# A change to a kernel

A Trainium2 kernel in raw Bass. Each change is traced through the code before it is run; then its result is given, and at the end why.

## The inputs

From the reference program:

~~~python
D_MODEL = 1024
BATCH = 1
SEQ = 256
DEPTH = 2
POOL_WINDOWS = (2, 4, 8, 16)
POOL_GROUP = 128
POOL_WIDTH = POOL_GROUP * len(POOL_WINDOWS)
ATTN_HEADS = 8
HEAD_DIM = 64
ATTN_WIDTH = ATTN_HEADS * HEAD_DIM
MOBA_BLOCK = 256
MOBA_TOPK = 3
Q_CHUNK = 64
RNN_BLOCKS = 10
RNN_BLOCK = 128
RNN_WIDTH = RNN_BLOCKS * RNN_BLOCK
RNN_CONV = 4
RG_C = 8.0
D_FF = 2816
FFN_CONV = 3
EPS = 1e-6
NEG_INF = -1e30
N_EVEN = (DEPTH + 1) // 2
N_ODD = DEPTH // 2
PLE_DIM = 256
Q_BLOCK = 128
MLA_HEADS = 8
MLA_Q_RANK = 256
MLA_KV_RANK = 128
MLA_NOPE = 64
MLA_ROPE = 32
MLA_V = 64
ROPE_THETA = 10000.0
DIFF_HEADS = 4
DIFF_QK = 64
DIFF_V = 128
WIN_HEADS = 8
WIN_KV_HEADS = 2
WIN_GROUP = WIN_HEADS // WIN_KV_HEADS
WIN_HEAD_DIM = 64
WINDOW = 128
N_ALIBI = DIFF_HEADS + WIN_HEADS
N_BRANCH = 3
BRANCH_WIDTH = 512
CONV_WIDTH = 3
IN_COLS = sum(IN_SPLITS)
_drawn_inputs = setup_inputs
def setup_inputs(seed=0):
    out = dict(first_inputs(seed))
    for name, value in second_inputs(seed + 1).items():
        if name != "x":
            out[name + "_2"] = value
    return out
def setup_inputs(seed=0):
    import zlib
    import numpy as np
    out = dict(_drawn_inputs(seed))
    spreads = {}
    factors = {'pa_q_gain': 4.505,
     'pa_k_gain': 4.939,
     'rg_b_a': 8.0,
     'rg_b_x': 8.0,
     'ffn_conv_b': 3.988,
     'g_q_lora_2': 8.0,
     'g_kv_lora_2': 8.0,
     'g_mla_q_2': 8.0,
     'g_mla_k_2': 8.0,
     'g_diff_q_2': 3.311,
     'g_diff_k_2': 3.445,
     'lam_q1_2': 9.197,
     'lam_q2_2': 8.0,
     'lam_k2_2': 5.05,
     'g_diff_out_2': 3.131,
     'g_win_q_2': 8.0,
     'g_win_k_2': 8.0,
     'conv_b_2': 5.702,
     'g_ple_2': 2.692,
     'g_ple_in_2': 7.198}
    for name, (base, spread) in spreads.items():
        noise = np.random.default_rng([zlib.crc32(name.encode()), seed]).standard_normal(out[name].shape)
        drawn = base * np.exp(spread * noise) if base else spread * noise
        out[name] = jnp.asarray(drawn.astype(out[name].dtype))
    for name, factor in factors.items():
        out[name] = (out[name] * factor).astype(out[name].dtype)
    return out
~~~

## The kernel

This version passes the check below. Parts that the changes do not touch are left out, as marked.

~~~python
from contextlib import ExitStack
import concourse.bass as bass
from concourse import mybir
ALU = mybir.AluOpType
ACT = mybir.ActivationFunctionType
AX = mybir.AxisListType
F32 = mybir.dt.float32
F32R = mybir.dt.float32r
I32 = mybir.dt.int32
P = 128
S = 256
D = 1024
DT = D // P
# ... lines 14 to 37 left out
def kind(stage):
    return stage.rstrip("01") if stage != "pa" else "pa"
def unit_bases():
    at, out = 0, {}
# ... lines 42 to 55 left out
    at, out = 0, {}
# ... lines 57 to 60 left out
def build(nc, W, XT, CON, CON0, VEC, PW, RW, PE_T, POSR, POSC, LAM, OUT, stages=STAGES):
# ... lines 62 to 65 left out
    with ExitStack() as ctx:
# ... lines 67 to 70 left out
        bank = [ctx.enter_context(nc.psum_tensor(f"bank{i}", [P, 512], F32)) for i in range(8)]
        raw = sb("raw", [P, NRAW, UW])
        w_hi = sb("w_hi", [P, NW, UW], F32R)
        esink = sb("esink", [P, 8, 2])
        w_lo = sb("w_lo", [P, NW, UW], F32R)
        x = sb("x", [P, DT, S])
        hf = sb("hf", [P, DT, S])
        sq = sb("sq", [P, DT, S])
        crs = sb("crs", [P, 3, S])
# ... lines 80 to 90 left out
        qk = sb("qk", [P, 25, S])
        val = sb("val", [P, 9 * S])
        lg = sb("lg", [P, 2, 512])
        pt = sb("pt", [P, 2, 512])
# ... lines 95 to 99 left out
        sums = sb("sums", [P, 24, 2])
        nsink = small[:, 1:9]
        rec = sb("rec", [P, 4, 2])
        dtmp = crs[:, 0].rearrange("p (a n) -> p a n", a=2)
# ... lines 104 to 107 left out
        hr = (crs[:, 0], crs[:, 1], lg[:, 1, 0:S])
# ... lines 109 to 119 left out
        def c_(name):
            a, w = con_at[name]
            return con[:, a:a + w]
# ... lines 123 to 127 left out
        names = """con_in gain_in vec_in pos_in pa_in pool_in rg_in pe_in out_done
            setup geo_trig geo_ready lam_exp rgc_act rgc_ready
            pick_in spread_in mask_in picked hi_done lo_done w_used
            x_up sq_ready sq_sum st_done rms_done rinv_done hhi_done h_ready scaled
            acc_done br_up mg_up ple_ev h2hi h2_ready
# ... lines 133 to 138 stand in the diff
            emb_ev est_sum est_done erms pehi pe_ready
            first_hi first_lo second_hi second_lo
            act_chain dve_chain pool_chain""".split()
        sems = {n: sem(n) for n in names}
# ... lines 143 to 145 left out
        def plus(c, i, k):
            return c if i is None else i * k + c
# ... lines 148 to 165 left out
        hys = [s for s in used if kind(s) == "hy"]
        atts = [s for s in used if kind(s) in ("pa", "hy")]
        ffs = [s for s in used if kind(s) in ("ffn", "hf")]
        ffs_hf = [s for s in used if kind(s) == "hf"]
        causals = [s for s in used if kind(s) == "ffn"]
        ples = [s for s in used if kind(s) == "ple"]
        def ff_base(s):
            return B[s] + (kind(s) == "hf")
        def stored(n):
            if "pa" in used and B["pa"] <= n < B["pa"] + UNITS["pa"]:
                return first + B["pa"] + PA_ORDER[n - B["pa"]]
            for a in ffs:
                u = n - ff_base(a)
                if kind(a) == "hf" and -1 <= u <= 32:
# ... lines 180 to 184 left out
            if "rg" in used and B["rg"] <= n < B["rg"] + UNITS["rg"]:
                return first + B["rg"] + RG_STORED.index(RG_ORDER[n - B["rg"]])
            for a in hys:
# ... lines 188 to 190 left out
        def scaled_before(s):
            return sum(SCALED[kind(a)] for a in used[:used.index(s)])
# ... lines 193 to 196 left out
        def parts_late(s, step):
            return kind(s) == "hf" or step == FF_STEPS - 1
        LAST = {"pa": [11], "ffn": [32], "rg": [14], "hf": [0, 33], "hy": [26, 28, 30, 34], "ple": [3]}
        gemms = [(s, j) for s in used for j in range(len(LAST[kind(s)]))]
        def ples_of(s):
            return ffs_hf.index(s)
        def acc_ready(eng, s, j, b):
            if b < 3:
                eng.wait_ge(sems["acc_done"], 3 * gemms.index((s, j)) + b + 1)
            else:
                eng.wait_ge(sems["w_used"], B[s] + LAST[kind(s)][j] + 1)
        def acc_free(eng, s, j, b):
            i = gemms.index((s, j))
            if i:
                ps, pj = gemms[i - 1]
                if kind(s) == "hf" and j:
# ... lines 213 to 215 left out
                elif kind(ps) == "hy" and pj < 3:
                    eng.wait_ge(sems["br_up"], 12 * hys.index(ps) + 4 * pj + b + 1)
                elif kind(ps) == "ple":
                    eng.wait_ge(sems["ple_ev"], 4 * ples.index(ps) + b + 1)
                else:
# ... lines 221 to 227 stand in the diff
            return slice(qt * S, (qt + 1) * S)
        def turned(s, qt, kt):
            at = P * (qt + kt) if kind(s) == "pa" else kt * S + qt * P
            return slice(at, at + P)
        def tiles_of(s, qt):
            return range(qt + 1) if kind(s) == "pa" else range(2)
        def total(s, what):
            n = 0
            for a in atts:
                if a == s:
                    break
                n += PLAN[kind(a)][what]
            return n
        def spread_bank(s, k):
# ... lines 242 to 245 left out
            return bank[2 + (total(s, "pairs") + k) % 4]
        def group_turns(s):
            return 4 if kind(s) == "pa" else 10
        def group_of(s, e):
            return bank[e % 4] if e < group_turns(s) else bank[(total(s, "groups") + e) % 2]
        def group_ready(eng, s, e):
# ... lines 252 to 254 left out
            elif e in (7, 8, 10, 11, 12):
                eng.wait_ge(sems["grp_done"], total(s, "parts") + {7: 1, 8: 2, 10: 3, 11: 4, 12: 5}[e])
            else:
                eng.wait_ge(sems["w_used"], ub + {9: 7, 13: 8, 14: 9, 15: 10, 16: 11, 17: 12}.get(e, e - 5) + 1)
        def scale_no(s, e):
            es = [0, 1, 2, 3] if kind(s) == "pa" else [0, 1, 2, 3, 4, 5, 6, 14, 15]
            return scaled_before(s) + es.index(e) + 1 if e in es else None
        def att_maps(s):
            out = []
            if kind(s) == "pa":
                for h in range(8):
                    p = 64 * (h % 2)
                    out.append(dict(q=[(h // 2, p, 64)], k=[(4 + h // 2, p, 64)], dist="causal", slope=2.0 ** -(h + 1),
                                    v=("pa", h), g=h // 4, slot=h % 4, w=64, sink=None, col=h))
                return out
            al = [2.0 ** (-8.0 * (i + 1) / 12) for i in range(12)]
            for h, m in ((0, 0), (1, 0), (0, 1), (1, 1), (2, 0), (3, 0), (2, 1), (3, 1)):
                t, p = 2 * m + h // 2, 64 * (h % 2)
                out.append(dict(q=[(t, p, 64)], k=[(4 + t, p, 64)], dist="plain", slope=al[8 + h],
                                v=("diff", h), g=h, slot=m, w=128, sink=None, col=2 * h + m))
# ... lines 275 to 286 stand in the diff
            o, w = {"pa": ((h // 4) * 512 + kt * 256 + (h % 4) * 64, 64),
                    "diff": ((h // 2) * 512 + kt * 256 + (h % 2) * 128, 128),
                    "mla": (1024 + kt * 512 + h * 64, 64), "win": (2048 + kt * 128 + h * 64, 64)}[which]
            return val[:, o:o + w]
        def ended(s, i):
            ms = att_maps(s)
# ... lines 293 to 299 stand in the diff
            return both[::-1] if kind(s) == "pa" else both
        def use_no(s, what):
            n = total(s, "maps") + total(s, "opairs")
            for i in range(PLAN[kind(s)]["maps"] + 1):
                for u in uses(s, i):
# ... lines 305 to 310 stand in the diff
            return pair(hf, p) if p < 4 else pair(qk, p - 4)
        cq = ot[:].rearrange("p a (b n) -> p (a b) n", b=2)
        block = ctx.enter_context(nc.Block())
        @block.sync
        def _(sp):
# ... lines 316 to 329 left out
            for n in range(NRAW, N_UNITS):
                sp.wait_ge(sems["lo_done"], n - NRAW + 1)
                sp.dma_start(raw[:, n % NRAW], W[stored(n)]).then_inc(raw_in[n % NRAW], 16)
                if n == NRAW:
                    for g in range(4):
                        rows = slice(32 * g, 32 * g + 32)
# ... lines 336 to 340 left out
                elif n == NRAW + 1:
# ... lines 342 to 344 left out
                elif n == NRAW + 2:
                    sp.dma_start(posr, POSR.broadcast_to([P, S])).then_inc(sems["pos_in"], 16)
                    sp.dma_start(posc, POSC).then_inc(sems["pos_in"], 16)
                    sp.dma_start(lamv, LAM.broadcast_to([P, 8 * 64])).then_inc(sems["pos_in"], 16)
# ... lines 349 to 356 left out
        def _(act):
            state = {"split": 2}
            link = Chain(act, "act_chain")
            def split(n0, i=None):
# ... lines 361 to 363 left out
                nc.scalar.activation(w_hi[:, n0 % NW], raw[:, n0 % NRAW], ACT.Copy).then_inc(sems["hi_done"], 1)
# ... lines 365 to 382 left out
            def norm(s, between=None):
# ... lines 384 to 389 left out
                else:
                    nc.scalar.activation(odr[:, 0, 0:1], eps, ACT.Copy)
                    act.wait_ge(first_in, 16)
                    nc.scalar.activation(w_hi[:, 0, 0:UW // 2], raw[:, 0, 0:UW // 2], ACT.Copy).then_inc(sems["first_hi"], 1)
# ... lines 394 to 397 left out
                    nc.scalar.activation(w_hi[:, 0, UW // 2:], raw[:, 0, UW // 2:], ACT.Copy).then_inc(sems["hi_done"], 1)
# ... lines 399 to 401 left out
                    nc.scalar.activation(w_hi[:, 1, 0:UW // 2], raw[:, 1, 0:UW // 2], ACT.Copy).then_inc(sems["second_hi"], 1)
                    act.wait_ge(raw_in[1], 16)
                    nc.scalar.activation(w_hi[:, 1, UW // 2:], raw[:, 1, UW // 2:], ACT.Copy).then_inc(sems["hi_done"], 1)
# ... lines 405 to 417 left out
            def ffn(s):
# ... lines 419 to 421 left out
                T = qk[:, 0:4, :]
# ... lines 423 to 428 left out
                def step(s0, i=None):
# ... lines 430 to 463 left out
                    nc.scalar.activation(pair(y_hi[:, y_slot(s0)], 0), pair(qk, 3), ACT.Copy).then_inc(sems["yhi"], 1)
# ... lines 465 to 490 left out
            def evacuate(s, e, dst, square=None, src=slice(0, 512)):
# ... lines 492 to 501 left out
                if square is not None:
                    last = nc.scalar.activation(square, b[:, src], ACT.Square)
                last.then_inc(sems["in_ev"], 1)
            def token_values(s, e, o, src=0, w=256):
# ... lines 506 to 508 left out
                for kt in range(2):
                    last = nc.scalar.activation(val[:, o + kt * w:o + (kt + 1) * w], b[:, src + kt * w:src + (kt + 1) * w],
                                                ACT.Copy, scale=rinv_t[:, S + kt:S + kt + 1])
                return last
            def set_slot(s, k):
                q = total(s, "pairs") + k
# ... lines 515 to 517 left out
            def set_root(s, j, dim, count):
                act.wait_ge(sems["hst_mm"], total(s, "pairs") + count)
                half = slice((j == 2) * S, (j == 2) * S + S)
                nc.scalar.activation(hr[j], bank[6][:, half], ACT.Sqrt, bias=eps, scale=1.0 / dim)\
                    .then_inc(sems["hroot"], 1)
            def turn(s, u):
                n = use_no(s, u)
                act.wait_ge(sems["pt_done"], n + 1)
                src = bank[6 + n % 2][:]
                if u[0] == "map":
                    w = 3 * P if kind(s) == "pa" else 4 * P
                    nc.scalar.activation(pt[:, u[1] % 2, 0:w], src[:, 0:w], ACT.Copy).then_inc(sems["pt_ev"], 1)
                elif kind(s) == "hy" and u[1] < 2:
                    nc.scalar.activation(ot_tiles(s, u[1]), src, ACT.Copy, scale=v_(f"g_dout{s[-1]}"))\
                        .then_inc(sems["pt_ev"], 1)
                else:
                    nc.scalar.activation(ot_tiles(s, u[1]), src, ACT.Copy).then_inc(sems["pt_ev"], 1)
            def softmax(s, i):
                m, n = att_maps(s)[i], total(s, "maps") + i
                act.wait_ge(sems["lp_done"], n + 1)
                for qt in range(2):
                    p = lg[:, i % 2, q_keys(s, qt)]
                    if m["dist"]:
                        src, sc = p, -1.0
                    else:
                        src, sc = bank[4 + i % 2][:, qt * S:(qt + 1) * S], 1.0
                    if m["sink"] is not None:
                        h = m["sink"]
                        nc.scalar.activation(esink[:, h, qt:qt + 1], v_(f"sink{s[-1]}", h), ACT.Exp,
                                             bias=nm[:, i, qt:qt + 1])
                    last = nc.scalar.activation(p, src, ACT.Exp, bias=nm[:, i, qt:qt + 1], scale=sc,
                                                accum_out=sums[:, m["col"], qt:qt + 1])
# ... lines 550 to 561 stand in the diff
                    if kind(s) == "hy" and i == n - 2:
                        branch_input(s, 0)
                        branch_input(s, 1)
# ... lines 565 to 570 stand in the diff
                                turn(s, u)
                    if i < n and not early and (i or kind(s) == "pa"):
                        softmax(s, i)
                    if kind(s) == "pa" and i == 7:
                        pooled(s, 0)
                    if kind(s) == "hy" and i == 9:
                        act.wait_ge(sems["od_ss"], hys.index(s) + 1)
                        nc.scalar.activation(odr[:], odss[:], ACT.Sqrt, bias=eps, scale=1.0 / 128)\
                            .then_inc(sems["od_root"], 1)
                    if kind(s) == "pa" and i == 5:
                        turn(s, ("pair", 0))
                        act.wait_ge(sems["pt_ev"], use_no(s, ("pair", 0)) + 1)
                        act.wait_ge(sems["w_used"], B[s] + 8)
                        to_h(s, hf, 2)
                    held = (9, n - 1) if kind(s) == "hy" else (5,)
# ... lines 586 to 589 left out
            def to_h(s, src, j):
                nc.scalar.activation(pair(h_hi, j), pair(src, j), ACT.Copy).then_inc(sems["h2hi"], 1)
            def pooled(s, j):
                act.wait_ge(sems["vec_in"], 16)
                act.wait_ge(sems["pm_done"], j + 1)
                for t in range(2):
                    last = nc.scalar.activation(hf[:, 2 * j + t], bank[4 + j][:, t * S:(t + 1) * S], ACT.Copy,
# ... lines 597 to 599 left out
                to_h(s, hf, j)
            def pa(s):
# ... lines 602 to 616 left out
                turn(s, ("pair", 1))
                act.wait_ge(sems["pt_ev"], use_no(s, ("pair", 1)) + 1)
# ... lines 619 to 626 left out
            def rg(s):
# ... lines 628 to 630 left out
                def scaled(u):
                    act.wait_ge(sems["scaled"], c0 + RG_SCALED.index(u) + 1)
# ... lines 633 to 647 left out
                for k in range(RG_STEPS):
                    hb = lambda t, c: rgh[:, 16 * k + 8 * t + c:16 * k + 8 * t + c + 1]
                    col = lambda v, t: v[:, 2 * k + t:2 * k + t + 1]
# ... lines 651 to 686 left out
            def hy(s):
# ... lines 688 to 693 left out
                for e in (2, 3, 4, 5):
                    after(ub + e)
                    if e == 3:
                        act.wait_ge(sems["cst_done"], 2 * L + 2)
                        for j, (dim, w) in enumerate(((256, 0), (128, 1))):
                            nc.scalar.activation(crs[:, j], bank[6][:, j * S:(j + 1) * S], ACT.Sqrt, bias=eps,
# ... lines 700 to 702 left out
                nc.scalar.activation(y_hi[:, 0].rearrange("p a n -> p (a n)"), ot[:, 0], ACT.Copy)
                nc.scalar.activation(y_hi[:, 1, 0], ot[:, 1, 0:S], ACT.Copy).then_inc(sems["chi"], 1)
# ... lines 705 to 725 left out
                b = bank[(total(s, "groups") + 15) % 2]
                nc.scalar.activation(qk[:, 12], b[:, 0:S], ACT.Copy)
# ... lines 728 to 733 left out
                after(ub + 12)
                attention(s, {2 * j + 1: ub + 13 + j for j in range(12)})
                act.dma_start(val[:, 0:512], PE_T[int(c)]).then_inc(sems["pe_in"], 16)
                act.wait_ge(sems["in_ev"], total(s, "groups") + 30)
                for b in range(3):
                    g = wide[:, 8 * b:8 * b + 8].rearrange("p a n -> p (a n)")
                    nc.scalar.activation(g, g, ACT.Sigmoid).then_inc(sems["sig_done"], 1)
# ... lines 741 to 747 stand in the diff
                for j in range(4):
                    act.wait_ge(sems["mg_up"], 4 * L + j + 1)
                    to_h(s, sq, j)
                after(ub + 30)
                act.wait_ge(sems["pe_in"], 16 * (L + 1))
                nc.scalar.activation(y_hi[:, 1].rearrange("p a n -> p (a n)"), val[:, 0:512], ACT.Copy).then_inc(sems["pehi"], 1)
                for n in range(31, 34):
                    after(ub + n)
            def ple(s):
                L, ub = ples.index(s), B[s]
                norm(s)
                after(ub + 1)
                i = used.index(s) + 1
                for b in range(4):
                    act.wait_ge(sems["scaled"], scaled_before(s) + b + 1)
                    nc.scalar.activation(pair(wide, 8 + b), bank[b][:], ACT.Sigmoid).then_inc(sems["ple_ev"], 1)
                    if i < len(used):
                        if b == 1:
                            after(ub + 2)
                        elif b == 2:
# ... lines 768 to 770 left out
            def hf_(s):
                L = ples_of(s)
                def embedding():
                    for b in range(4):
                        acc_ready(act, s, 0, b)
                        for t in range(2):
                            nc.scalar.activation(wide[:, 2 * b + t], bank[b][:, t * S:(t + 1) * S], ACT.Copy,
# ... lines 778 to 781 left out
                nc.scalar.activation(crs[:, 1], bank[3][:, 0:S], ACT.Sqrt, bias=eps, scale=1.0 / D).then_inc(sems["erms"], 1)
                ffn(s)
            act.wait_ge(sems["setup"], 1)
            for s in used:
# ... lines 786 to 791 left out
                else:
                    {"pa": pa, "rg": rg, "hy": hy, "hf": hf_, "ple": ple}[k](s)
        @block.vector
        def _(dve):
# ... lines 796 to 821 left out
            def norm(s, between=None):
# ... lines 823 to 844 left out
                V.tensor_tensor(sq[:, 0], sq[:, 0], sq[:, 1], ALU.add).then_inc(sems["sq_sum"], 1)
# ... lines 846 to 851 left out
                V.reciprocal(rinv_t[:, 0:w], rinv_t[:, 0:w]).then_inc(sems["rinv_done"], 1)
# ... lines 853 to 860 left out
            def evacuate(s, e, dst):
                group_ready(dve, s, e)
                z = group_of(s, e)[:].rearrange("p (a n) -> p a n", a=2)
                V.tensor_tensor(dst, z, rinv.unsqueeze(1).broadcast_to([P, 2, S]), ALU.mult).then_inc(sems["in_ev"], 1)
# ... lines 865 to 870 left out
            def update(s, j):
                for b in range(4):
                    acc_ready(dve, s, j, b)
                    V.tensor_tensor(pair(x, b), pair(x, b), bank[b][:], ALU.add).then_inc(sems["x_up"], 1)
                    onward(s, b)
            def embedding(s):
# ... lines 877 to 880 left out
                V.tensor_tensor(wide[:, 8], wide[:, 8], wide[:, 9], ALU.add).then_inc(sems["est_sum"], 1)
            def ffn(s):
# ... lines 883 to 885 left out
                T = qk[:, 0:4, :]
# ... lines 887 to 968 left out
            def geometry(part):
                A, K = geo[:, 2], geo[:, 3]
                if part == 0:
# ... lines 972 to 981 left out
                    V.tensor_reduce(lamt[:, 0:4], lamp, AX.X, ALU.add).then_inc(sems["lam_exp"], 1)
# ... lines 983 to 990 left out
                else:
                    V.tensor_tensor(c_("win_mask"), c_("win_mask"), pair(geo, 0), ALU.add)
            def cosines():
                dve.wait_ge(sems["geo_trig"], 2)
                link(V.tensor_tensor(half_sin, half_sin, half_sin, ALU.mult))
                V.tensor_scalar(geo[:, 2], half_sin, -2.0, 1.0, ALU.mult, ALU.add).then_inc(sems["geo_ready"], 1)
                dve.wait_ge(sems["geo_ready"], 1)
                dve.wait_ge(sems["lam_exp"], 2)
                for a in range(2):
                    link(V.tensor_tensor(lamt[:, 8 + a:9 + a], lamt[:, 4 + 2 * a:5 + 2 * a], lamt[:, 5 + 2 * a:6 + 2 * a],
                                         ALU.subtract))
                    link(V.tensor_scalar(lamt[:, 8 + a:9 + a], lamt[:, 8 + a:9 + a], LAM0[a], None, ALU.add))
            def set_scale(s, j):
                dve.wait_ge(sems["hroot"], total(s, "sets") + j + 1)
                V.reciprocal(hr[j], hr[j]).then_inc(sems["hr_ready"], 1)
            def head_norm(s, k, tiles, gains):
                q = total(s, "pairs") + k
# ... lines 1008 to 1012 left out
            def logits(s, i):
                m, n = att_maps(s)[i], total(s, "maps") + i
                dve.wait_ge(sems["s_done"], n + 1)
                src = bank[4 + i % 2]
                if m["dist"]:
                    if i >= 2:
                        dve.wait_ge(sems["pt_done"], use_no(s, ("map", i - 2)) + 1)
                    w = 3 * P if m["dist"] == "causal" else 4 * P
                    d = {"causal": pa_con[:, 0:w], "win": c_("win_mask"),
# ... lines 1022 to 1024 left out
                    if m["dist"] == "causal":
                        for qt in range(2):
                            red = V.tensor_reduce(nm[:, i, qt:qt + 1], lg[:, i % 2, q_keys(s, qt)], AX.X, ALU.min)
                    else:
                        red = V.tensor_reduce(nm[:, i], lg[:, i % 2].rearrange("p (a n) -> p a n", a=2), AX.X, ALU.min)
                    if m["sink"] is not None:
                        link(red)
                        red = V.tensor_scalar(nm[:, i], nm[:, i], nsink[:, m["sink"]:m["sink"] + 1], None, ALU.min)
                else:
                    red = V.tensor_reduce(nm[:, i], src[:].rearrange("p (a n) -> p a n", a=2), AX.X, ALU.max, negate=True)
                red.then_inc(sems["lp_done"], 1)
            def outputs(s, g):
                K, ms = kind(s), att_maps(s)
# ... lines 1038 to 1053 stand in the diff
                        last = V.tensor_tensor(dst[:, q], src[:, q], rec[:, 0:4, q].unsqueeze(2).broadcast_to([P, 4, 64]),
                                               ALU.mult)
                    last.then_inc(sems["o_ev"], 1)
                    return
                h, L = g, hys.index(s)
                link(V.tensor_scalar(rec[:, 1], rec[:, 1], lamt[:, 8 + int(s[-1]):9 + int(s[-1])], None, ALU.mult))
                for q in range(2):
                    last = V.tensor_scalar(dtmp[:, q], O[:, q * S + 128:q * S + 256], rec[:, 1, q:q + 1], None, ALU.mult)
                link(last)
                od = ot[:, h // 2].rearrange("p (q h d) -> p q h d", q=2, h=2)[:, :, h % 2]
                for q in range(2):
                    last = V.scalar_tensor_tensor(out=od[:, q], in0=O[:, q * S:q * S + 128], scalar=rec[:, 0, q:q + 1],
                                                  in1=dtmp[:, q], op0=ALU.mult, op1=ALU.subtract)
                last.then_inc(sems["od_free"], 1)
                dve.wait_ge(sems["od_free"], 4 * L + h + 1)
                for q in range(2):
                    link(V.tensor_tensor(dtmp[:, q], od[:, q], od[:, q], ALU.mult))
# ... lines 1071 to 1076 stand in the diff
                    .then_inc(sems["h2_ready"], 1)
            def attention(s, fillers):
                n = PLAN[kind(s)]["maps"]
                logits(s, 0)
                logits(s, 1)
                if kind(s) == "hy":
# ... lines 1083 to 1088 left out
                    pg = lambda t: v_("pa_gain", t)
                    head_norm(s, 2, (2, 3), (pg(2), pg(3)))
                    head_norm(s, 3, (6, 7), (pg(6), pg(7)))
                    after(B[s] + 4)
# ... lines 1093 to 1098 stand in the diff
                        evacuate(s, *fillers[i][1:])
                    if kind(s) == "pa" and i == 5:
                        low_heads(s, 0, 2)
                    if i + 2 < n:
                        logits(s, i + 2)
                    if kind(s) == "hy" and i == 11:
                        L = hys.index(s)
                        dve.wait_ge(sems["od_root"], L + 1)
                        link(V.reciprocal(odr[:], odr[:]))
                        link(V.tensor_scalar(odr[:], odr[:], 1.0 - LAM0[int(s[-1])], None, ALU.mult))
                        for p in range(2):
                            for q in range(2):
                                o = ot[:, p].rearrange("p (q h d) -> p q h d", q=2, h=2)[:, q]
                                last = V.tensor_tensor(o, o, odr[:, 2 * p:2 * p + 2, q].unsqueeze(2)
                                                       .broadcast_to([P, 2, 128]), ALU.mult)
# ... lines 1114 to 1124 stand in the diff
                for e in range(2):
                    scale_group(s, e)
                    after(ub + e)
                dve.wait_ge(sems["vec_in"], 16)
# ... lines 1129 to 1149 left out
            def rg_constants():
                dve.wait_ge(sems["rgc_act"], 2)
                e, ln, u, msk, t = rgt[:, 1], rgt[:, 2], rgt[:, 3], rgt[:, 4], rgt[:, 5]
                link(V.tensor_scalar(u, e, 1.0, -1.0, ALU.add, ALU.add))
                link(V.tensor_scalar(msk, u, 0.0, None, ALU.is_equal))
                link(V.tensor_tensor(u, u, msk, ALU.add))
                link(V.tensor_tensor(ln, ln, msk, ALU.add))
                link(V.reciprocal(u, u))
# ... lines 1158 to 1160 left out
                link(V.tensor_tensor(t, t, ln, ALU.add))
# ... lines 1162 to 1164 left out
            def rg(s):
                norm(s)
                at = lambda u: B[s] + RG_ORDER.index(u)
                def gate(k):
                    dve.wait_ge(sems["w_used"], at(f"g{k}") + 1)
                    g = qk[:, 2:4] if k % 2 == 0 else qk[:, 22:24]
                    V.tensor_tensor(g, bank[4][:].rearrange("p (a n) -> p a n", a=2),
                                    rinv.unsqueeze(1).broadcast_to([P, 2, S]), ALU.mult).then_inc(sems["scaled"], 1)
# ... lines 1173 to 1186 left out
                def gates(k):
# ... lines 1188 to 1194 left out
                    V.scalar_tensor_tensor(out=pair(qk, 6), in0=pair(qk, 6), scalar=1.0, in1=pair(qk, 4),
                                           op0=ALU.add, op1=ALU.mult).then_inc(sems["rm"], 1)
# ... lines 1197 to 1260 left out
            def low_merged(s, j):
                dve.wait_ge(sems["h2hi"], 4 * atts.index(s) + j + 1)
                V.tensor_tensor(pair(h_lo, j), pair(sq, j), pair(h_hi, j).bitcast(F32), ALU.subtract)\
                    .then_inc(sems["h2_ready"], 1)
            def hy(s):
# ... lines 1266 to 1294 left out
                rotate(crs[:, 2:3], 1, bank[7], 2 * L).then_inc(sems["kro_done"], 1)
# ... lines 1296 to 1307 left out
                dve.wait_ge(sems["bc_done"], total(s, "pairs") + 10)
# ... lines 1309 to 1341 left out
            def ple(s):
# ... lines 1343 to 1346 left out
                for b in range(4):
# ... lines 1348 to 1355 left out
                    V.tensor_tensor(pair(x, b), pair(x, b), pair(wide, 8 + b), ALU.add).then_inc(sems["x_up"], 1)
# ... lines 1357 to 1367 left out
        def _(pool):
# ... lines 1369 to 1386 left out
            def pooling(s):
                pool.wait_ge(sems["pa_in"], 32)
                for half in range(2):
                    pool.wait_ge(sems["in_ev"], total(s, "groups") + 6 + half)
# ... lines 1391 to 1434 left out
        def _(pe):
            T = nc.tensor
# ... lines 1437 to 1530 left out
            def ffn(s):
                f, ub, causal = ffs.index(s), ff_base(s), kind(s) == "ffn"
                def step(s0, i=None):
# ... lines 1534 to 1537 left out
                    if s0:
                        unit(a, i)
                        if s0 >= 2:
                            if causal:
                                pe.wait_ge(sems["cvu"], plus(FF_STEPS * causals.index(s) + s0 - 1, i, 2))
# ... lines 1543 to 1578 left out
            def embedding_sum(s):
                pe.wait_ge(sems["est_sum"], ples_of(s) + 1)
                T.matmul(bank[3][:, 0:S], ones, wide[:, 8], start=True, stop=True).then_inc(sems["est_done"], 1)
# ... lines 1582 to 1598 left out
            def set_stat(s, half, k, pairs, group, before=None):
                if group is not None:
                    pe.wait_ge(sems["in_ev"], total(s, "groups") + group + 1)
# ... lines 1602 to 1609 left out
                m.then_inc(sems["hst_mm"], len(pairs))
# ... lines 1611 to 1615 left out
            def broadcast(s, j, k, pairs):
                q = total(s, "pairs") + k
                pe.wait_ge(sems["hr_ready"], total(s, "sets") + j + 1)
                if kind(s) == "hy" and k >= 10:
                    pe.wait_ge(sems["qk_done"], q)
                    pe.wait_ge(sems["rope_done"], hys.index(s) + 1)
                elif q + len(pairs) > 4:
                    pe.wait_ge(sems["qk_done"], q + len(pairs) - 4)
# ... lines 1624 to 1633 left out
            def broadcast_ropes(s, j, k, half):
                q = total(s, "pairs") + k
                pe.wait_ge(sems["hr_ready"], total(s, "sets") + j + 1)
# ... lines 1637 to 1642 left out
            def scores(s, i):
                ms = att_maps(s)
                for j in (i - 2, i - 1):
                    if j >= 0:
                        pe.wait_ge(sems["lp_done" if ms[j]["dist"] else "exp_done"], total(s, "maps") + j + 1)
                if kind(s) == "pa" and i == 4:
                    pe.wait_ge(sems["qk_done"], total(s, "pairs") + 4)
                n = len(ms[i]["q"])
                for qt in range(2):
                    for a in range(n):
                        for m, b in ((ms[i], bank[4]), (ms[i + 1], bank[5])):
                            (tq, p, w), (tk, _, _) = m["q"][a], m["k"][a]
                            keys = q_keys(s, qt)
                            last = T.matmul(b[:, keys], qk[p:p + w, tq, qt * P:(qt + 1) * P],
                                            qk[p:p + w, tk, 0:keys.stop - keys.start], start=a == 0, stop=a == n - 1)
                            if qt and a == n - 1:
                                last.then_inc(sems["s_done"], 1)
            def transposed(s, u):
                n = use_no(s, u)
                if n >= 2:
                    pe.wait_ge(sems["pt_ev"], n - 1)
                b = bank[6 + n % 2]
                if u[0] == "map":
                    pe.wait_ge(sems["exp_done"], total(s, "maps") + u[1] + 1)
                    src = lg[:, u[1] % 2]
                else:
                    pe.wait_ge(sems["o_ev"], total(s, "opairs") + u[1] + 1)
                    src = ot[:, u[1] % 2]
                for qt in range(2):
                    for kt in range(2):
                        if u[0] == "map":
                            if kt not in tiles_of(s, qt):
                                continue
                            to, at = turned(s, qt, kt), q_keys(s, qt).start + kt * P
                        else:
                            to, at = slice(kt * S + qt * P, kt * S + qt * P + P), qt * S + kt * P
                        m = T.transpose(b[:, to], src[:, at:at + P], c_("ident"))
                m.then_inc(sems["pt_done"], 1)
            def outputs(s, i):
                m = att_maps(s)[i]
                g = total(s, "ogroups") + m["g"]
                if kind(s) == "pa" and i == 0:
                    pe.wait_ge(sems["qk_done"], total(s, "pairs") + 4)
                if kind(s) == "pa" and i == 4:
                    pe.wait_ge(sems["in_ev"], total(s, "groups") + 8)
# ... lines 1688 to 1697 stand in the diff
                    o = b[:, qt * S + m["slot"] * m["w"]:qt * S + (m["slot"] + 1) * m["w"]]
                    for kt in tiles_of(s, qt):
                        last = T.matmul(o, pt[:, i % 2, turned(s, qt, kt)], value(m["v"], kt),
# ... lines 1701 to 1714 stand in the diff
                        transposed(s, u)
            def half_units(s, n0, e0, count):
                def fill(i):
                    if i >= 2 * count:
# ... lines 1719 to 1727 left out
            def pa(s):
                ub = B[s]
                p0, g0 = total(s, "pairs"), total(s, "groups")
# ... lines 1731 to 1742 left out
                set_stat(s, 0, 2, [two(2), two(6)], 3, ("hroot", total(s, "sets") + 1))
# ... lines 1744 to 1754 left out
                a = atts.index(s)
# ... lines 1756 to 1758 left out
                transposed(s, ("map", 0))
# ... lines 1760 to 1771 left out
                def pooled(j):
                    pe.wait_ge(sems["lp_done"], total(s, "maps") + 7 + j)
# ... lines 1774 to 1787 left out
                pe.wait_ge(sems["o_ev"], total(s, "opairs") + 1)
# ... lines 1789 to 1793 left out
                def pair_one():
                    pe.wait_ge(sems["o_ev"], total(s, "opairs") + 2)
# ... lines 1796 to 1803 left out
            def rg(s):
# ... lines 1805 to 1811 left out
                def gate(k):
# ... lines 1813 to 1815 left out
                    pe.wait_ge(sems["scaled"], c0 + RG_SCALED.index(f"g{k - 1}") + 1)
# ... lines 1817 to 1860 left out
            def hy(s):
# ... lines 1862 to 1869 left out
                def latent_sums():
# ... lines 1871 to 1874 left out
                    T.matmul(bank[6][:, S:2 * S], ones, sq[:, 6], start=True, stop=True).then_inc(sems["cst_done"], 1)
# ... lines 1876 to 1879 left out
                T.matmul(bank[7][:, 0:S], c_("perm"), crs[:, 2], start=True, stop=True).then_inc(sems["rope_mm"], 1)
# ... lines 1881 to 1891 left out
                def latent_values(kt):
# ... lines 1893 to 1895 left out
                    m.then_inc(sems["grp_done" if kt == 0 else "w_used"], 1)
# ... lines 1897 to 1907 left out
                set_stat(s, 0, 7, [[((c_("rope"), t, False), t) for t in range(2)]], 9)
# ... lines 1909 to 1911 left out
                set_stat(s, 0, 10, [[((c_("krope"), g, False), 0) for g in (2, 3)]], None, ("krsq", L + 1))
# ... lines 1913 to 1923 left out
                for t in range(2):
                    m = T.matmul(bank[7][:, t * S:(t + 1) * S], c_("perm"), qk[:, 17 + t], start=True, stop=True)
# ... lines 1926 to 1938 left out
                for b in range(3):
                    for j in range(2):
                        p = 2 * b + j
                        pe.wait_ge(sems["b_ready"], 6 * L + p + 1)
# ... lines 1943 to 1952 stand in the diff
                    pe.wait_ge(sems["h2_ready"], 4 * atts.index(s) + j + 1)
                    onto(s, 3, ub + 31 + j, h_parts(j), j == 0, j == 3)
            def ple(s):
# ... lines 1956 to 1960 left out
                onto_last_two(s, 0, ub + 2, [h_parts(2), h_parts(3)], used.index(s) + 1 < len(used))
            for s in used:
                k = kind(s)
                if k in ("ffn", "hf"):
                    ffn(s)
                else:
                    {"pa": pa, "rg": rg, "hy": hy, "ple": ple}[k](s)
def const_table():
    import numpy as np
    at, width = columns(CONSTS)
# ... lines 1971 to 1976 left out
    put("ident", np.eye(P))
# ... lines 1978 to 2133 left out
~~~

## The check

Each version is built for the chip and then run in the instruction-level simulator with its race detector on. The run must end, and the outputs must be finite and agree with the reference within bounds. A version can fail by a data race, a semaphore race, a deadlock, NaN or inf, wrong values, a read of memory that it has not written, or a refusal by the build. The simulator fills memory that was never written with NaN and refuses most reads of bytes that still belong to an earlier tile. The race detector takes semaphore waits and drains, with what follows from them, as order. Queue order serves between TensorE's matmuls and transposes, except in the row-tile case below; on another engine it does not order a compute instruction's write after an earlier compute instruction's read, whatever the distance. It also counts as data races, when nothing orders them, two engines on one PSUM bank and 32-partition quadrant, reads included; two matmuls from different row tiles of one tiling mode into one bank and quadrant; and two Pool instructions in which different Q7 cores both read or both write the same 16 partitions, the cores being counted from each operand's start partition. A wait on an engine's compute instruction covers its earlier compute instructions. Most reads of SBUF or PSUM bytes last written under another tensor's name are refused, padding included.

## Change 1, to the kernel above

~~~diff
--- before.py
+++ after.py
@@ -133,6 +133,7 @@
             grp_done in_ev hst_mm krsq hroot hr_ready bc_done qk_done
             cst_done crms cf_done chi c_ready rope_mm rope_done kro_done
             s_done lp_done exp_done pt_done pt_ev pv_done o_ev od_free od_ss od_root
+            row_rec row_mm row_ev row_out
             pool_p pm_done psc sig_done bhi b_ready
             tu tg cvu cvg gelu ymul yhi ffy
             rgelu rexp rgin rtx xcv rmm rsig rth rm rsb rgy ryhi ry_ready
@@ -221,7 +222,7 @@
                     eng.wait_ge(sems["x_up"], 4 * NORM[ps] + b + 1)
         PLAN = {
             "pa": dict(groups=8, parts=0, pairs=4, sets=2, maps=8, ogroups=2, opairs=2),
-            "hy": dict(groups=30, parts=5, pairs=13, sets=3, maps=24, ogroups=8, opairs=6)}
+            "hy": dict(groups=30, parts=5, pairs=13, sets=3, maps=24, ogroups=12, opairs=2)}
         def q_keys(s, qt):
             if kind(s) == "pa":
                 return slice(qt * P, qt * P + (qt + 1) * P)
@@ -275,12 +276,12 @@
             for h in (0, 4, 1, 5, 2, 6, 3, 7):
                 p = 64 * (h // 4)
                 out.append(dict(q=[(8 + h % 4, p, 64)], k=[(12, p, 64)], dist="win", slope=al[h],
-                                v=("win", h // 4), g=4 + h // 4, slot=h % 4, w=64, sink=h, col=8 + h))
+                                v=("win", h // 4), g=4 + h % 4, slot=h // 4, w=64, sink=h, col=8 + h))
             for h in range(8):
                 p, r = 64 * (h % 2), 32 * (h % 4)
                 out.append(dict(q=[(13 + h // 2, p, 64), (17 + h // 4, r, 32)],
                                 k=[(19 + h // 2, p, 64), (23 + h // 4, r, 32)], dist=None, slope=None,
-                                v=("mla", h), g=6 + h // 4, slot=h % 4, w=64, sink=None, col=16 + h))
+                                v=("mla", h), g=8 + h // 2, slot=h % 2, w=64, sink=None, col=16 + h))
             return out
         def value(v, kt):
             which, h = v
@@ -293,7 +294,7 @@
             if i < 0 or i >= len(ms):
                 return None
             return ms[i]["g"] if all(m["g"] != ms[i]["g"] for m in ms[i + 1:]) else None
-        TURNS = {"pa": {5: [0], 8: [1]}, "hy": {12: [0], 13: [1], 16: [2], 17: [3], 21: [4], 24: [5]}}
+        TURNS = {"pa": {5: [0], 8: [1]}, "hy": {12: [0], 13: [1]}}
         def uses(s, i):
             n = PLAN[kind(s)]["maps"]
             both = ([("map", i)] if i < n else []) + [("pair", p) for p in TURNS[kind(s)].get(i, [])]
@@ -305,6 +306,17 @@
                     if u == what:
                         return n
                     n += 1
+        def row_no(s, k):
+            return 8 * hys.index(s) + k + 1
+        def row_bank(s, k):
+            return bank[2 + (total(s, "ogroups") + 4 + k) % 2]
+        def row_cols(k):
+            a = (8 + k) if k < 4 else (16 + 2 * (k - 4))
+            return slice(a, a + 5, 4) if k < 4 else slice(a, a + 2)
+        row_inv = (crs[:, 1], crs[:, 2])
+        row_wide = crs[:, 0]
+        row_pair = lambda k: rec[:, 2 * (k % 2):2 * (k % 2) + 2]
+        rows_of = {2: 4, 3: 4, 4: 6, 5: 8}
         def ot_tiles(s, p):
             if kind(s) == "pa":
                 return pair(hf, 2 + p)
@@ -550,12 +562,19 @@
                 last.then_inc(sems["exp_done"], 1)
             def branch_input(s, p):
                 ub = B[s]
-                act.wait_ge(sems["pt_ev"], use_no(s, ("pair", p)) + 1)
-                if p >= 2:
+                if p < 2:
+                    act.wait_ge(sems["pt_ev"], use_no(s, ("pair", p)) + 1)
+                else:
+                    act.wait_ge(sems["row_out"], 8 * hys.index(s) + rows_of[p])
                     act.wait_ge(sems["w_used"], ub + 25 + p - 1)
                     after(ub + 25 + p - 2)
                 nc.scalar.activation(y_hi[:, p % 2].rearrange("p a n -> p (a n)"), ot_tiles(s, p), ACT.Copy)\
                     .then_inc(sems["bhi"], 1)
+            def row_copy(s, k):
+                act.wait_ge(sems["pv_done"], total(s, "ogroups") + 4 + k + 1)
+                if k >= 2:
+                    act.wait_ge(sems["row_out"], row_no(s, k - 2))
+                nc.scalar.activation(row_inv[k % 2], row_bank(s, k)[:, S:2 * S], ACT.Copy).then_inc(sems["row_ev"], 1)
             def attention(s, fillers):
                 n = PLAN[kind(s)]["maps"]
                 for i in range(n + 1):
@@ -565,6 +584,8 @@
                     early = i % 2 == 1 and i < n and not att_maps(s)[i]["dist"] or kind(s) == "pa" and i == 7
                     if early:
                         softmax(s, i)
+                    if kind(s) == "hy" and i % 2 and i >= 11:
+                        row_copy(s, (i - 11) // 2)
                     if i:
                         for u in uses(s, i - 1):
                             if kind(s) == "hy" or u[0] == "map":
@@ -741,7 +762,7 @@
                     if b < 2:
                         branch_input(s, b + 2)
                     if b == 0:
-                        turn(s, ("pair", 5))
+                        row_copy(s, 7)
                 branch_input(s, 4)
                 branch_input(s, 5)
                 after(ub + 29)
@@ -1038,16 +1059,11 @@
                 mine = sorted((m for m in ms if m["g"] == g), key=lambda m: m["col"])
                 a, n, gg = mine[0]["col"], len(mine), total(s, "ogroups") + g
                 dve.wait_ge(sems["pv_done"], gg + 1)
-                if mine[0]["sink"] is not None:
-                    h = mine[0]["sink"]
-                    link(V.tensor_tensor(sums[:, a:a + n], sums[:, a:a + n], esink[:, h:h + n], ALU.add))
                 link(V.reciprocal(rec[:, 0:n], sums[:, a:a + n]))
                 O = bank[2 + gg % 2]
                 pairs = total(s, "opairs")
-                if K == "pa" or g >= 4:
-                    p = g if K == "pa" else g - 2
-                    if p >= 2:
-                        dve.wait_ge(sems["pt_done"], use_no(s, ("pair", p - 2)) + 1)
+                if K == "pa":
+                    p = g
                     src = O[:].rearrange("p (q h d) -> p q h d", q=2, h=4)
                     dst = ot[:, p % 2].rearrange("p (q h d) -> p q h d", q=2, h=4)
                     for q in range(2):
@@ -1071,6 +1087,29 @@
                 last = V.tensor_reduce(odss[:, h], dtmp, AX.X, ALU.add)
                 if h == 3:
                     last.then_inc(sems["od_ss"], 1)
+            def row_recs(s, k):
+                a, r = row_cols(k), row_pair(k)
+                dve.wait_ge(sems["exp_done"], total(s, "maps") + 8 + 2 * k + 2)
+                if k < 4:
+                    link(V.tensor_tensor(sums[:, a], sums[:, a], esink[:, k:k + 5:4], ALU.add))
+                link(V.reciprocal(r, sums[:, a]))
+                if k:
+                    dve.wait_ge(sems["row_mm"], row_no(s, k - 1))
+                for qt in range(2):
+                    last = V.tensor_copy(row_wide[:, qt * P:(qt + 1) * P].rearrange("p (c n) -> p c n", c=2),
+                                         r[:, :, qt].unsqueeze(2).broadcast_to([P, 2, 64]))
+                last.then_inc(sems["row_rec"], 1)
+            def row_outputs(s, k):
+                b, z = row_bank(s, k), row_inv[k % 2]
+                dve.wait_ge(sems["row_ev"], row_no(s, k))
+                if k >= 4:
+                    V.tensor_tensor(qk[:, k - 4], b[:, 0:S], z, ALU.mult).then_inc(sems["row_out"], 1)
+                    return
+                to = slice(64 * (k % 2), 64 * (k % 2) + 64)
+                for c in range(2):
+                    at = slice(64 * c, 64 * c + 64)
+                    last = V.tensor_tensor(hf[to, 4 + 2 * c + k // 2], b[at, 0:S], z[at], ALU.mult)
+                last.then_inc(sems["row_out"], 1)
             def low_heads(s, n, j):
                 dve.wait_ge(sems["h2hi"], 4 * atts.index(s) + n + 1)
                 V.tensor_tensor(pair(h_lo, j), pair(hf, j), pair(h_hi, j).bitcast(F32), ALU.subtract)\
@@ -1093,6 +1132,8 @@
                 for i in range(1, n, 2):
                     if i + 1 < n:
                         logits(s, i + 1)
+                    if kind(s) == "hy" and i >= 11:
+                        row_outputs(s, (i - 11) // 2)
                     if i in fillers and fillers[i][2] is None:
                         values(s, fillers[i][1], 512)
                     elif i in fillers:
@@ -1114,11 +1155,16 @@
                             last.then_inc(sems["o_ev"], 1)
                     if kind(s) == "pa" and i == 7:
                         low_heads(s, 1, 0)
-                    for e in (i - 1, i):
-                        if ended(s, e) is not None:
-                            outputs(s, ended(s, e))
+                    if kind(s) == "hy" and i >= 9:
+                        row_recs(s, (i - 9) // 2)
+                    else:
+                        for e in (i - 1, i):
+                            if ended(s, e) is not None:
+                                outputs(s, ended(s, e))
                     if i in fillers:
                         after(fillers[i][0])
+                if kind(s) == "hy":
+                    row_outputs(s, 7)
             def pa(s):
                 ub = B[s]
                 norm(s)
@@ -1688,10 +1734,7 @@
                 if kind(s) == "hy" and i == 0:
                     pe.wait_ge(sems["in_ev"], total(s, "groups") + 18)
                 if m["slot"] == 0 and m["g"] >= 2:
-                    if kind(s) == "hy" and m["g"] - 2 < 4:
-                        pe.wait_ge(sems["od_free"], 4 * hys.index(s) + m["g"] - 1)
-                    else:
-                        pe.wait_ge(sems["o_ev"], total(s, "opairs") + m["g"] - 2 - 2 + 1)
+                    pe.wait_ge(sems["od_free"], 4 * hys.index(s) + m["g"] - 1)
                 pe.wait_ge(sems["pt_ev"], use_no(s, ("map", i)) + 1)
                 b = bank[2 + g % 2]
                 for qt in range(2):
@@ -1701,14 +1744,35 @@
                                         start=kt == 0, stop=kt == tiles_of(s, qt)[-1])
                 if ended(s, i) is not None:
                     last.then_inc(sems["pv_done"], 1)
+            def row_weights(s, k):
+                if k < 2:
+                    pe.wait_ge(sems["od_free"], 4 * hys.index(s) + 3 + k)
+                else:
+                    pe.wait_ge(sems["row_out"], row_no(s, k - 2))
+                pe.wait_ge(sems["row_rec"], row_no(s, k))
+                b = row_bank(s, k)
+                for qt in range(2):
+                    m = T.transpose(b[:, S + qt * P:S + (qt + 1) * P], row_wide[:, qt * P:(qt + 1) * P], c_("ident"))
+                m.then_inc(sems["row_mm"], 1)
+            def row_pairs(s, k):
+                ms, i, b = att_maps(s), 8 + 2 * k, row_bank(s, k)
+                row_weights(s, k)
+                pe.wait_ge(sems["pt_ev"], use_no(s, ("map", i + 1)) + 1)
+                for kt in range(2):
+                    for c in range(2):
+                        last = T.matmul(b[64 * c:64 * c + 64, 0:S], value(ms[i + c]["v"], kt), pt[:, c, kt * S:(kt + 1) * S],
+                                        start=kt == 0, stop=kt == 1, skip_group_check=True)
+                last.then_inc(sems["pv_done"], 1)
             def attention(s, fill):
                 n = PLAN[kind(s)]["maps"]
                 for i in range(n):
                     if i % 2 and i + 1 < n:
                         scores(s, i + 1)
                     fill(i)
-                    if i:
+                    if 1 <= i <= 8:
                         outputs(s, i - 1)
+                    elif i >= 10 and i % 2 == 0:
+                        row_pairs(s, (i - 10) // 2)
                     if i == 0:
                         pe.wait_ge(sems["qk_done"], total(s, "pairs") + 13)
                     for u in uses(s, i):
@@ -1943,10 +2007,9 @@
                         if p == 0:
                             pe.wait_ge(sems["in_ev"], g0 + 30)
                             onto(s, b, ub + 25, y_parts(0), True, False, between={
-                                2: lambda: outputs(s, 23),
-                                4: lambda: pe.wait_ge(sems["o_ev"], total(s, "opairs") + 5),
-                                6: lambda: pe.wait_ge(sems["o_ev"], total(s, "opairs") + 6)})
-                            transposed(s, ("pair", 5))
+                                2: lambda: row_pairs(s, 7),
+                                4: lambda: pe.wait_ge(sems["row_out"], row_no(s, 6)),
+                                6: lambda: pe.wait_ge(sems["row_out"], row_no(s, 7))})
                         else:
                             onto(s, b, ub + 25 + p, y_parts(p % 2), j == 0, j == 1)
                 for j in range(4):
~~~

### Trace

1. Hunks in order.
- Semaphores `row_rec`, `row_mm`, `row_ev`, `row_out` are added.
- `PLAN["hy"]`: `ogroups` 8→12, `opairs` 6→2.
- Win maps take `g=4 + h % 4`, mla maps `g=8 + h // 2`, two maps per group.
- `TURNS["hy"]` keeps only pairs 0 and 1.
- Helpers: `row_bank` (banks 2/3), `row_inv` = `crs[:, 1]`, `crs[:, 2]`, `row_wide` = `crs[:, 0]`, `row_pair` in `rec`, `rows_of`.
- ACT: `branch_input` for p≥2 waits on `row_out`; `row_copy` copies bank columns 256:512 to `row_inv`, at odd i≥11 and after the attention loop for k=7.
- DVE: the sink add and the g≥4 path leave `outputs`; `row_recs` and `row_outputs` write `sums`, `rec`, `row_wide`, `hf`, `qk[:, 0:4]`.
- PE: `row_weights` (two transposes), `row_pairs` (four matmuls), a new call pattern, and `row_out` waits in the `onto` call.

2. Counts. Maps 8..15 have heads 0,4,1,5,2,6,3,7, so row k<4 holds heads k and k+4 (g=4+k); rows 4..7 hold mla heads 2(k-4), 2(k-4)+1. `pv_done` gets 4 from diff `outputs` plus 8 from `row_pairs`, which is 12 = `ogroups`. `row_copy` waits for total+4+k+1, matching. `row_recs` runs at i=9..23 (k=0..7). `row_pairs` runs at i=10..22 (k=0..6) plus k=7 in `onto`. `row_copy` and `row_outputs` run at i=11..23 plus k=7. Each row semaphore gains 8 per layer, as `row_no` assumes. `o_ev` gains 2 at i==11, equal to `opairs`.

3. Does the chain close a cycle? DVE at i: `logits(i+1)`, `row_outputs((i-11)//2)`, `logits(i+2)`, `row_recs((i-9)//2)`. At i=11, `row_outputs(0)` needs `row_ev` 1 from ACT i=11, which needs `pv_done` from PE i=10. That needs `row_rec` 1 (DVE i=9) and `pt_ev` of map 9 (ACT turns it at i=10). `logits(12)` precedes it on DVE and needs `scores(12)` at PE i=11, after `row_pairs(0)`, which needs nothing from DVE i=11. For k=7, `row_pairs(7)` needs `row_out` of k=5, `row_rec` 8 and the turn of map 23, and ACT reaches `row_copy(7)` after `branch_input(s, 2)`, needing `row_out` 4. `after` and `onto` are left out. No cycle shows in the printed lines.

4. Values. `matmul(b[64c:64c+64, 0:S], value, pt[:, c, kt*S:(kt+1)*S])`: `turned` for hy puts `pt` at `kt * S + qt * P`, so the moving operand is [keys, 256 queries] and the output is [64 dims, 256 queries]. Map i+c with i even sits in slot c. `row_wide` holds, per query partition, columns (qt, c, 64); transposing gives partitions (c, 64) by query, the matching layout. `row_cols(0)` = `slice(8, 13, 4)` gives columns 8 and 12 (heads 0, 4); `esink[:, 0:5:4]` matches. For k=3, `esink[:, 3:8:4]` gives 3 and 7. Head k+4c lands in `hf[64*(k%2).., 4+2c+k//2]`: heads 0,1 in tile 4, heads 6,7 in tile 7, which are pairs 2 and 3. Mla rows fill `qk` 0..3, pairs 4 and 5. `rows_of` 4,4,6,8 agrees.

5. PSUM bits. The Trainium skill, PSUM — Partial Sum Buffer, says a first matmul clears the bits only on the quadrants it writes, and leaves data. The c=0 group uses quadrants 0-1 and c=1 uses 2-3, so the interleaved groups are independent. The transposes come first and their data in columns 256:512 survives. Both matmuls read rows from partition 0, so these are column tiles, not row tiles.

6. Bank users. PE writes of row k end before `pv_done`; ACT reads after it; DVE reads after `row_ev`; PE returns to that bank at k+2 after `row_out` of k. For k=0,1, `od_free` 3 and 4 follow the DVE reads of groups 2 and 3, banks of the same parity. No two engines meet on banks 2/3 within the loop.

7. Operand partitions in `row_outputs`. For k=0, c=1: `b[64:128]`, `z[64:128]`, output `hf[0:64]`. One input is PSUM and one SBUF, so the two-SBUF-input rule does not bite. Both starts are quadrant-aligned. Whether an output may start at another partition than its inputs is not refused by anything printed; the Trainium skill, VectorE: DVE Perf Modes, models the output's start quadrant separately from the inputs'. This remains a small build risk.

8. `row_wide` aliases `dtmp` (`crs[:, 0]`). The last reader of `dtmp` is `last = V.tensor_reduce(odss[:, h], dtmp, AX.X, ALU.add)` in diff `outputs`, not linked; for h=3 it increments `od_ss`. Groups 2 and 3 end at maps 6 and 7, so both run at DVE i=7. The next write of `crs[:, 0]` is the `tensor_copy` in `row_recs(0)` at DVE i=9. Is that write ordered after the read? Queue order does not count. Candidate orders:
- DVE waits on its own instructions between them cover earlier ones. `logits(10)` and `logits(11)` at i=9 have a sink and call `link(red)`. `row_recs(0)` itself calls `link` on the add and on the reciprocal before the copy.
- `Chain` is left out; its use between dependent instructions, with semaphore `dve_chain`, points to an increment followed by a wait.
With either link the DVE has waited on an instruction later than the reduce, which covers it. The same links cover the write of `rec[:, 0:2]` by the reciprocal: for k=0 the linked add precedes it.

9. `rec` reuse for k≥4, where no add precedes `link(V.reciprocal(r, ...))`. The slot was last read by the copies of row k-2. `row_recs(k-1)` linked its reciprocal after those copies, so the write is covered. `row_wide` is rewritten after `row_mm` of k-1, closing the PE read.

10. `row_inv`. `row_copy(k)` writes after `row_out` of k-2 for k≥2. For k=0,1 the earlier users of `crs[:, 1]` (`hr[1]`) and `crs[:, 2]` (rope) belong to the setup before attention. PE waits `qk_done` 13 at i==0, and ACT has since waited on PE and DVE semaphores many times, so those reads precede transitively. The rope lines themselves are left out.

11. New DVE writes into `hf[:, 4:8]` and `qk[:, 0:4]`. Formerly ACT wrote them after `pt_done` at PE i=16 and later. `qk` 0..3 are diff queries, read by scores of maps 0..7; `row_outputs(4)` follows `pv_done` from PE i=18, which covers them. `hf` tiles 4..7 are now written from DVE i=11. Their earlier readers are partly left out; printed GEMM lines read `h_parts` and `y_parts`, and `low_heads` uses `h_hi`, `h_lo`. The final `between` waits on `row_out` guard the accumulators reaching banks 2 and 3.

12. `pt` reuse. The turn of map j overwrites slot j%2 after `pt_done` of that use. `row_pairs(k)` reads maps 8+2k and 9+2k at PE i=10+2k, issued before `transposed(map 10+2k)` in the same iteration. That `pt_done` covers the matmuls, and map 11+2k comes later still. For k=7 no map follows.

13. Sink inputs. `exp_done` 8+2k+2 covers the softmax of map 9+2k, whose last activation follows the `esink` writes of both maps. The removed `pt_done` wait guarded `ot`, which g≥4 no longer writes.

14. Weighing. No certain fault appears. The riskiest new access is the write of `row_wide` over `dtmp`, closed by `link(V.reciprocal(r, sums[:, a]))`. Residual risks are the partition-shifted DVE output and unseen readers of `hf`. The forecast is a pass.

Verdict before the run: it passes the check (chance of passing: 76 in 100).

### Result

The version deadlocked.

~~~text
DeadlockException: Deadlock detected!
simulate(): machine quiescent with 11 timeline(s) still parked — deadlock:
  Core 0: PE waits for DVE, DVE waits for ACT, ACT waits for PE.
  The program has branches, so an instruction said to be still to come may never run.
  Core 0: PE is stuck at I-11252 (EventSemaphore, just before kernel.py:1485): row_out (Sem166) is 7 and must be >= 8. DVE I-4367 (TensorTensor, kernel.py:1106) would add 1, but DVE is stuck at it; 8 more instructions would add to it.
  Core 0: DVE is stuck at I-4367 (TensorTensor, kernel.py:1106): row_ev (Sem165) is 7 and must be >= 8. ACT I-1793 (Activation, kernel.py:577) would add 1, but comes 4 instructions after I-1788, where ACT is stuck; 8 more instructions would add to it.
  Core 0: ACT is stuck at I-1788 (EventSemaphore, just before kernel.py:376): w_used (Sem121) is 118 and must be >= 119. PE I-11264 (Matmult, kernel.py:1487) would add 1, but comes 12 instructions after I-11252, where PE is stuck; 96 more instructions would add to it.
  Core 0: PL is stuck at I-5734 (Tenso
~~~

## Trying a fix

PE has `row_out` at 7 and needs 8, which DVE's `row_outputs(s, 7)` adds. DVE needs `row_ev` 8, which ACT's `row_copy(s, 7)` adds. ACT is stuck with `w_used` at 118, needing 119, four instructions earlier. That fits `branch_input(s, 2)`, whose `act.wait_ge(sems["w_used"], ub + 25 + p - 1)` asks for `ub + 26`. PE adds that count at the end of unit `ub + 25`, inside which the new `between` entry 6 waits for row 7. The replaced `turn(s, ("pair", 5))` fed no wait inside that unit; `row_copy(s, 7)`, put in its place, does. The PL line is cut. The repair must issue the copy before `branch_input(s, 2)`. The `between` waits must stay, since the unit reuses banks 2 and 3. Later `branch_input` calls then follow the copy.

~~~diff
--- before.py
+++ after.py
@@ -760,8 +760,8 @@
                     g = wide[:, 8 * b:8 * b + 8].rearrange("p a n -> p (a n)")
                     nc.scalar.activation(g, g, ACT.Sigmoid).then_inc(sems["sig_done"], 1)
+                    if b == 0:
+                        row_copy(s, 7)
                     if b < 2:
                         branch_input(s, b + 2)
-                    if b == 0:
-                        row_copy(s, 7)
                 branch_input(s, 4)
                 branch_input(s, 5)
~~~

`row_copy(s, 7)` now needs only `pv_done` from `row_pairs(s, 7)`, before the stuck PE wait, and `row_out` 6, already reached. Its `row_ev` lets DVE raise `row_out` to 8, PE finish the unit, and ACT pass `w_used`. No count changes, and the copy keeps its bank and buffer waits. The risk is what the deadlock hid: the merge of the branches, unseen readers of `hf`, and the second layer. A pass is likely. Chance of passing: 80 in 100.

The patched version passed the check.

The passing run confirms that moving `row_copy(s, 7)` ahead of `branch_input` clears the cycle, and that nothing it hid fails the check; the patched version was not run on a chip. The patch cures the fault: no wait is added or dropped, and the whole change stays. ACT now starts the input copy of pair 2 only after row 7's copy. The other printed `row_copy` calls stand inside the attention loop and need no such move.

## Why change 1 failed

The rule comes from the code and the message: each engine runs its stream in order, so a wait never passes if the instruction that would meet it is queued behind another wait that itself needs the first one to pass.

The same ACT wait on `w_used` stood in the passing kernel. There hooks 4 and 6 in `between` waited on `o_ev`, which DVE raised after `pv_done` with no late ACT step, and `transposed(s, ("pair", 5))` came after `onto`.

A chip would hang too (not run): the Trainium skill, Debugging Trainium Hangs, names unsatisfiable semaphore waits as a cause.

The trace in hindsight. Step 3 visited the place and read it only in part: "ACT reaches `row_copy(7)` after `branch_input(s, 2)`, needing `row_out` 4." It listed only the new wait and skipped the next line of the same `else` branch. It also followed PE only as far as hook 2 and did not ask what hook 6 needs.

`onto` is left out, but `acc_ready` waits for `B[s] + LAST[kind(s)][j] + 1`, which shows that unit n completes at `w_used` n+1. "No cycle shows in the printed lines" is therefore false, and step 14 inherits the error.

Step 11 treated those hooks only as a "guard" for banks 2 and 3. It also said `low_heads` uses `h_hi`, `h_lo`; it reads `pair(hf, j)` as well. The partition-shifted output doubted in step 7 stands in the patched version, which built and passed.

To carry over. When a change adds an engine to a producer chain that another engine waits on in the middle of a unit, list every wait, old ones included, queued ahead of the new instruction. Check that none needs anything that the waiting engine does only after its own wait, such as the end of that unit, above all on the last trip peeled out of the loop.
